# A change to a kernel

A Trainium2 kernel in raw Bass. Each change is traced through the code before it is run; then its result is given, and at the end why.

## The inputs

From the reference program:

~~~python
D_MODEL = 1024
BATCH = 1
SEQ = 1024
DEPTH = 1
CHUNK = 64
Q_BLOCK = 128
EPS = 1e-6
N_BRANCHES = 4
BRANCH_WIDTH = D_MODEL // 4
HEADS = 4
HEAD_DIM = BRANCH_WIDTH // HEADS
D_FF = 4 * D_MODEL
DN_DK = HEAD_DIM
DN_DV = HEAD_DIM
CONV_K = 4
MLA_NOPE = HEAD_DIM
MLA_ROPE = HEAD_DIM // 2
MLA_V = HEAD_DIM
MLA_Q_LORA = D_MODEL // 4
MLA_KV_LORA = D_MODEL // 8
ROPE_THETA = 10000.0
GLA_DK = HEAD_DIM // 2
GLA_DV = HEAD_DIM
GLA_RANK = 16
GLA_TAU = 16.0
FOX_DH = HEAD_DIM
IN_SIZES = (
    HEADS * (2 * DN_DK + DN_DV), HEADS * DN_DV, HEADS, HEADS,
    MLA_Q_LORA, MLA_KV_LORA, MLA_ROPE,
    HEADS * GLA_DK, HEADS * GLA_DK, HEADS * GLA_DV, HEADS * GLA_DV, GLA_RANK,
    HEADS * FOX_DH, HEADS * FOX_DH, HEADS * FOX_DH, HEADS,
)
IN_WIDTH = sum(IN_SIZES)
CTX_LEN = 256
GRID_W = 64
N_MIXERS = 4
BRANCH_W = D_MODEL // 2
MIX_W = N_MIXERS * BRANCH_W
HEAD_DIM_2 = 64
N_HEADS_A = BRANCH_W // HEAD_DIM_2
A_CONV = 4
RG_C = 8.0
B_CONV = 3
C_CONV = 31
N_IN_SLOTS = 11
def setup_inputs(seed=0):
    out = dict(first_inputs(seed))
    for name, value in second_inputs(seed + 1).items():
        if name != "x":
            out[name + "_2"] = value
    return out
def setup_inputs(seed=0):
    import zlib
    import numpy as np
    out = dict(_drawn_inputs(seed))
    spreads = {}
    factors = {'mla_q_norm': 5.526,
     'mla_kv_norm': 3.896,
     'ctx_2': 46.04,
     'mod_b_2': 3.359,
     'norm_g_2': 4.476,
     'a_br_2': 59.477,
     'a_bi_2': 42.465,
     'c_ln_g_2': 174.918,
     'c_ln_b_2': 200.0,
     'c_pw_b_2': 200.0,
     'd_b_2': 37.552,
     'd_scale_2': 8.0,
     'gla_gate_bias': 5.248,
     'c_ctx_2': 8.0}
    for name, (base, spread) in spreads.items():
        noise = np.random.default_rng([zlib.crc32(name.encode()), seed]).standard_normal(out[name].shape)
        drawn = base * np.exp(spread * noise) if base else spread * noise
        out[name] = jnp.asarray(drawn.astype(out[name].dtype))
    for name, factor in factors.items():
        out[name] = (out[name] * factor).astype(out[name].dtype)
    return out
~~~

## The kernel

This version passes the check below. Parts that the changes do not touch are left out, as marked.

~~~python
from contextlib import ExitStack
import numpy as np
import concourse.bass as bass
from concourse import mybir
F32 = mybir.dt.float32
F32R = mybir.dt.float32r
ALU = mybir.AluOpType
ACT = mybir.ActivationFunctionType
AX_X = mybir.AxisListType.X
P = 128
S = 1024
D = 1024
# ... lines 13 to 28 left out
        self.c, self.engine, self.sem, self.base = c, engine, c.steps[engine], c.base[engine]
# ... lines 30 to 43 left out
    def value(self, name, k=None, i=0):
        return i * self.n + (self.base + self.place(name, k))
# ... lines 46 to 295 left out
class EarlyGates:
# ... lines 297 to 411 left out
    def sp_program(self, sp):
# ... lines 413 to 417 left out
        for u in range(self.n):
# ... lines 419 to 424 left out
            elif self.following:
                source, first, kt = self.following
                sp.wait_ge(c.low_ready, self.u0 + u + 1)
                sp.dma_start(c.raw[:, s, 0:kt * P],
                             source[first + u + 2 - self.n]).then_inc(c.loaded[s], 16)
# ... lines 430 to 488 left out
        pes = Steps(c, "pe", [("turned", BLK)])
# ... lines 490 to 712 left out
        pes = Steps(c, "pe", [("turned", 4)])
# ... lines 714 to 763 left out
    pes = Steps(c, "pe", [("turned", 4)])
# ... lines 765 to 825 left out
        pes = Steps(c, "pe", ["sums", ("spread", 4), ("turned", 2)])
# ... lines 827 to 1010 left out
        pes = Steps(c, "pe", [("kk", 4), "tok"]
                    + sum([[(f"a_inverse{n}", 2)]
                           + ([carried["pe"][n]] if n < 5 else [])
                           + ([(f"grow{n}", 2)] if n < 5 else []) + [(f"grow_turned{n}", 2)]
                           for n in levels], []) + [("uw", 4)])
# ... lines 1016 to 1356 left out
        pes = Steps(c, "pe", ["read0", "add0", "read1", "add1"])
# ... lines 1358 to 1416 left out
        pes = Steps(c, "pe", ["gate"])
# ... lines 1418 to 1507 left out
        pes = Steps(c, "pe", ["attn", "turned", "kv0", "kv1", "read0", "read1", "out"])
# ... lines 1509 to 1631 left out
        pes = Steps(c, "pe", [("sums", 2), ("k", 2), ("q", HEADS), ("v", 4)])
# ... lines 1633 to 1782 left out
        pes = Steps(c, "pe", [("spread", HEADS)])
# ... lines 1784 to 1867 left out
        pes, act = Steps(c, "pe", pe_spec), Steps(c, "act", act_spec)
# ... lines 1869 to 2051 left out
        pes, act = Steps(c, "pe", pe_spec), Steps(c, "act", act_spec)
# ... lines 2053 to 2261 left out
def split(nc, c, src, dst, wait=None, meanwhile=None):
# ... lines 2263 to 2288 left out
        self.nc, self.c, self.tiles, self.dst, self.wait = nc, c, tiles, dst, wait
# ... lines 2290 to 2324 left out
HIDDEN_PAIRS = 16
PLAIN_PAIRS = 2
ROW_PAIRS = 4
SEVEN = (2, 5, 1, 6, 7, 3, 4)
QUARTERS = KT // 2
# ... lines 2330 to 2334 left out
BACK_PAIRS = KT // 2
BACK_THIRDS = (HIDDEN_PAIRS - ROW_PAIRS) // QUARTERS
def mlp(nc, c, t, h, y, u_parts):
    with ExitStack() as ctx:
# ... lines 2339 to 2342 left out
        into_pairs = list(range(first_pair, HIDDEN_PAIRS))
        n_into = 7 * len(into_pairs)
        n_back = 7 * BACK_PAIRS * BACK_THIRDS
        n_all = n_into + n_back
        kept_pairs = HIDDEN_PAIRS - ROW_PAIRS
        def into_at(m):
            return first_pair + m // 7, m % 7
        def into_place(pair, k):
            return 7 * (pair - first_pair) + k
        def back_at(m):
            g, third = divmod(m - n_into, BACK_THIRDS)
            return g // BACK_PAIRS, g % BACK_PAIRS, third
        def back_place(turn, pair, third):
            return n_into + (turn * BACK_PAIRS + pair) * BACK_THIRDS + third
        def product_of(m):
# ... lines 2358 to 2360 left out
            return n_into + turn * BACK_PAIRS + pair, SEVEN[turn]
# ... lines 2362 to 2366 left out
        def quarter(tile, n, x, ks=slice(0, QUARTERS)):
            kh, half = n // 2, n % 2
            return tile[:, kh * QUARTERS + ks.start:kh * QUARTERS + ks.stop, x,
                        half * HALF:(half + 1) * HALF]
        right_of = {2: (h, 0), 5: (h, 3), 1: (u_parts, 0), 6: (u_parts, 1), 7: (u_parts, 2),
                    3: (u_parts, 3), 4: (h, 2)}
        back_quarters = [[(h, 1), (h, 0), (h, 3)], [(u_parts, 0), (u_parts, 1), (u_parts, 2)]]
# ... lines 2374 to 2384 left out
        halves_split = [(third, n) for third in range(BACK_THIRDS) for n in range(2)]
        early_high = {into_place(15, 1): (0, 0), into_place(15, 2): (0, 1),
                      into_place(15, 4): (1, 0), into_place(15, 5): (1, 1),
                      into_place(15, 6): (2, 0), n_into: (2, 1)}
        split_high, split_low = {}, {}
        for m, (third, n) in early_high.items():
            split_high[m] = (0, third, n)
            split_low[m + 1] = (0, third, n)
        for turn in range(6):
            for third, n in halves_split:
                m = back_place(turn, third + 1, n)
                split_high[m] = (turn + 1, third, n)
                split_low[m + 1] = (turn + 1, third, n)
        rows_high = {back_place(6, 0, 0) + 3 + k: k for k in range(KT)}
# ... lines 2399 to 2402 left out
        def sums_in(m):
# ... lines 2404 to 2409 left out
            if pair - 1 >= kept_pairs:
# ... lines 2411 to 2414 left out
        def copies_spec(m):
# ... lines 2416 to 2418 left out
            ends = m < n_into or back_at(m)[2] == BACK_THIRDS - 1
            return [(f"copied{g}", 2)] if ends and kind in COPIED else []
        def sums_spec(m):
            if m < 0:
                return []
            g, kind = product_of(m)
            ends = m < n_into or back_at(m)[2] == BACK_THIRDS - 1
            return [(f"summed{g}", len(SUMMED[kind]))] if ends and kind in SUMMED else []
        def finished_pair(m):
            pair, k = (HIDDEN_PAIRS, m - n_into) if m >= n_into else into_at(m)
            return (pair - 1, k) if k in (1, 2) else (None, None)
        a_spec = ["slice_high0", "unit_high2", "relu0_0", "slice_high1", "square0_0",
                  "unit_high3", "relu0_1", "square0_1", "slice_high2", "slice_high3", "high0",
                  "high1", "last_high"]
        v_spec = [f"{n}0" for n in ("plain", "s1_", "s67_", "s3_", "slice_low")] + ["unit_low2"]
        v_spec += [f"{n}1" for n in ("plain", "s1_", "s67_", "s3_")] + ["unit_low3", "slice_low1"]
        v_spec += [f"{n}2" for n in ("plain", "s1_", "s67_", "s3_", "slice_low")]
        v_spec += [f"w12_{first_pair}", f"w5_{first_pair}"]
        v_spec += [f"{n}3" for n in ("plain", "s1_", "s67_", "s3_", "slice_low")]
        v_spec += ["low0", "plain_b", "plain_a", "plain_last", "low1"]
        for m in range(n_all + 1):
            a_spec += high_spec(m + 2) + copies_spec(m - 1)
            v_spec += sums_spec(m - 1)
            pair, k = finished_pair(m)
            if k == 1:
                a_spec += [f"relu{pair}_{r}" for r in (1, 0)]
            elif k == 2:
                a_spec += [f"square{pair}_{r}" for r in (1, 0)]
            if m < n_into:
                pair, k = into_at(m)
                if k == 0:
                    v_spec += [f"w67_{pair}"]
                if pair + 1 < HIDDEN_PAIRS and k == 4:
                    v_spec += [f"w12_{pair + 1}"]
                if pair + 1 < HIDDEN_PAIRS and k == 5:
                    v_spec += [f"w5_{pair + 1}"]
            later = m + 3
            if n_into <= later < n_all and ADDED[product_of(later)[1]][1] is not None:
                v_spec += [f"weights_added{later}"]
            if m + 2 < n_all:
                v_spec += [f"low{m + 2}"]
            if m == 1:
                v_spec += ["last_low"]
            if m < n_into:
                v_spec += [f"sum{pair_}_{i}" for pair_, i in sums_in(m)]
            if m in split_high:
                a_spec += ["split_high{}_{}_{}".format(*split_high[m])]
            if m in split_low:
                v_spec += ["split_low{}_{}_{}".format(*split_low[m])]
            if m in rows_high:
                a_spec += [f"rows_high{rows_high[m]}"]
            if m in rows_low:
                v_spec += [f"rows_low{rows_low[m]}"]
        act, vecs = Steps(c, "act", a_spec), Steps(c, "vec", v_spec)
        pes = Steps(c, "pe", [f"plain{n}" for n in range(4)] + [f"m{m}" for m in range(n_all)])
        u0, l0 = c.units, list(c.loads)
        assert c.ahead == (t["w_mlp"].tensor.name, 0, KT)
        c.ahead = (t["w_mlp_rows"].tensor.name, 0, KT)
        c.units += 2
        c.loads = [n + 1 for n in l0]
        pair_loaded = [c.sem(f"hidden_pair_loaded_{n}") for n in range(2)]
        back_loaded = [c.sem(f"back_weights_loaded_{n}") for n in range(4)]
        quarter_loaded = [c.sem(f"hidden_quarter_loaded_{n}") for n in range(BACK_THIRDS)]
        rows_loaded = [c.sem(f"hidden_rows_loaded_{n}") for n in range(2)]
        pair_stored = [c.sem(f"hidden_pair_stored_{n}") for n in range(2)]
        sum_stored = [c.sem(f"hidden_sum_stored_{n}") for n in range(4)]
        plain_pieces = ((0, 1), (1, 1), (1, 0), (0, 0))
        place_of = {kind: n for n, kind in enumerate(SEVEN)}
        def stored_sum(pair, i):
            return 5 * pair + i
        def evacuated(eng, m):
            g, kind = product_of(m)
            if kind in COPIED:
                eng.wait_ge(act.sem, act.value(f"copied{g}"))
            else:
                eng.wait_ge(vecs.sem, vecs.value(f"summed{g}"))
        def products_end(m):
            return m if m < n_into else m + BACK_THIRDS - 1 - back_at(m)[2]
        with nc.Block() as block:
            @block.sync
            def _(sp):
                def load_pair(pair):
# ... lines 2501 to 2512 stand in the diff
                    a, b, _ = ADDED[SEVEN[turn]]
                    source = t["w_mlp_back"][pair, third]
                    if b is None:
                        sp.dma_start(raw_ring[n][:, 0:HALF], source[a]).then_inc(back_loaded[n], 16)
                    else:
                        sp.dma_start(raw_ring[n].rearrange("p (b n) -> p b n", b=2),
                                     source[a:b + 1:b - a].rearrange("b p n -> p b n")).then_inc(
                                         back_loaded[n], 16)
                load_pair(1)
                load_pair(2)
                sp.wait_ge(vecs.sem, vecs.value("unit_low3"))
                load_pair(3)
                for m in range(n_all):
                    if m < n_into:
                        pair, k = into_at(m)
# ... lines 2528 to 2549 stand in the diff
                                sp.wait_ge(pair_stored[n], 16 * HIDDEN_PAIRS)
                        if m in rows_high or m + 1 in rows_high:
                            pass
                        for k in range(KT):
                            if m == back_place(6, 0, 0) + k:
                                sp.dma_start(u_parts[:, k, 1, :].bitcast(F32),
                                             t["hidden_rows"][k]).then_inc(rows_loaded[k % 2], 16)
                    q = m + 5
                    if n_into <= q < n_all:
                        before = q - 4
                        if before >= n_into:
                            sp.wait_ge(vecs.sem, vecs.value(f"low{before}"))
                        else:
                            sp.wait_ge(vecs.sem, vecs.value(
                                f"low{into_place(14 if q < n_into + 2 else 15, 6)}"))
                        load_back(q)
                for s in range(2):
                    sp.wait_ge(vecs.sem, vecs.value(f"low{n_all - 4 + s}"))
# ... lines 2568 to 2575 stand in the diff
                            pool.dma_start(t["hidden_rows"][2 * (pair - kept_pairs) + r],
                                           hidden_row(pair, r)).then_inc(stored, 16)
                        continue
                    for kind, r in ((5, 1), (2, 0)):
                        pool.wait_ge(act.sem, act.value(f"square{pair}_{r}"))
                        pool.dma_start(t["hidden_sums"][place_of[kind]][pair],
                                       hidden_half(pair, r, r)).then_inc(stored, 16)
                    for i, (kind, *_) in enumerate(SUMS):
                        n = stored_sum(pair, i)
# ... lines 2585 to 2590 stand in the diff
                    a.wait_ge(vecs.sem, vecs.value(f"s3_{j}"))
                    nc.scalar.copy(u_parts[:, j::QUARTERS, 0, :], quarter_sums).then_inc(
                        act.step(f"slice_high{j}"), 1)
                def unit_high(u):
                    a.wait_ge(pair_loaded[1], 32)
                    a.wait_ge(c.unit_done, u0 + u - 1)
                    nc.scalar.copy(c.parts[:, u % 2, 0, 0:D], raw_2[:, u % 2, :]).then_inc(
                        act.step(f"unit_high{u}"), 1)
                def relu(pair, r):
                    row = hidden_row(pair, r)
                    if pair == 0:
                        a.wait_ge(c.unit_done, u0 + r + 1)
                        source = c.banks(2 * r)
                    elif pair < PLAIN_PAIRS:
                        a.wait_ge(pes.sem, pes.value("plain2" if r else "plain3"))
                        source = c.banks(4 + 2 * r)
                    else:
                        a.wait_ge(vecs.sem, vecs.value(
                            f"summed{into_place(pair, 6 if True else 5)}"))
                        source = row
                    nc.scalar.activation(row, source, ACT.Relu).then_inc(
                        act.step(f"relu{pair}_{r}"), 1)
                def square(pair, r):
                    row = hidden_row(pair, r)
                    a.wait_ge(act.sem, act.value(f"relu{pair}_{r}"))
                    nc.scalar.activation(row, row, ACT.Square).then_inc(
                        act.step(f"square{pair}_{r}"), 1)
                def weights_of(m):
                    if m < n_into:
                        pair, k = into_at(m)
                        kind = SEVEN[k]
                        raw = pair_raw[pair % 2]
                        if kind in (3, 4):
                            a.wait_ge(pair_loaded[pair % 2], 32 * (pair // 2 + pair % 2))
                            return raw[:, kind - 3, columns(kind - 3)]
                        a.wait_ge(vecs.sem, vecs.value(
                            f"w{'12' if kind < 3 else '5' if kind == 5 else '67'}_{pair}"))
                        return added[:, {1: 0, 2: 1, 5: 2, 6: 3, 7: 4}[kind], :]
                    n = (m - n_into) % 4
                    if ADDED[product_of(m)[1]][1] is not None:
                        a.wait_ge(vecs.sem, vecs.value(f"weights_added{m}"))
                    else:
                        a.wait_ge(back_loaded[n], 16 * ((m - n_into) // 4 + 1))
                    return raw_ring[n][:, 0:HALF]
                def high(m):
                    source = weights_of(m)
                    before = f"m{m - 4}" if m >= 4 else {0: "plain2", 1: "plain1", 2: "plain3",
                                                         3: "plain0"}[m]
                    a.wait_ge(pes.sem, pes.value(before))
                    nc.scalar.copy(part(m, 0), source).then_inc(act.step(f"high{m}"), 1)
                def copies(m):
                    g, kind = product_of(m)
                    a.wait_ge(pes.sem, pes.value(f"m{m}"))
                    for n, (r, half, sign) in enumerate(COPIED[kind]):
                        if m < n_into:
                            pair = into_at(m)[0]
                            to = hidden_half(pair, r, half)
                            if n == 0 and kind == SEVEN[0]:
                                a.wait_ge(pair_stored[pair % 2], 32 * (pair // 2))
                                if pair - 2 < kept_pairs:
                                    a.wait_ge(vecs.sem, vecs.value(f"sum{pair - 2}_4"))
                        else:
                            pair = back_at(m)[1]
                            to = back_half(pair, r, half)
                            if n == 0 and kind == SEVEN[0] and pair < 2:
                                a.wait_ge(pair_stored[pair], 16 * HIDDEN_PAIRS)
                            if n == 0 and kind == SEVEN[0] and pair == 2:
                                for q in range(4):
                                    a.wait_ge(sum_stored[q], 16 * (5 * kept_pairs // 4))
                        nc.scalar.activation(to, c.psum[:, bank(m), :], ACT.Copy,
                                             scale=sign).then_inc(act.step(f"copied{g}"), 1)
                def split_quarter(turn, third, n):
                    tile, q = back_quarters[turn % 2][third]
                    ks = slice(2 * n, 2 * n + 2)
                    a.wait_ge(quarter_loaded[third], 16 * (turn + 1))
                    nc.scalar.copy(quarter(tile, q, 0, ks), quarter(tile, q, 1, ks).bitcast(F32)
                                   ).then_inc(act.step(f"split_high{turn}_{third}_{n}"), 1)
                a.wait_ge(c.scratch_stored, c.stored)
                slice_high(0)
                unit_high(2)
# ... lines 2671 to 2682 left out
                nc.scalar.copy(h[:, QUARTERS:, 0, 0:HALF],
                               plain_tiles.rearrange("p k (n s) -> p (k n) s", n=2)).then_inc(
                                   act.step("last_high"), 1)
                for m in range(n_all + 1):
# ... lines 2687 to 2697 left out
                    if m in split_high:
                        split_quarter(*split_high[m])
# ... lines 2700 to 2708 left out
            def _(v):
# ... lines 2710 to 2714 left out
                def slice_sums(j):
# ... lines 2716 to 2718 left out
                    tt(plain_tiles, h[:, j::QUARTERS, 0, :].bitcast(F32),
                       h[:, j::QUARTERS, 1, :].bitcast(F32), ALU.add).then_inc(
# ... lines 2721 to 2728 left out
                def slice_low(j):
                    v.wait_ge(act.sem, act.value(f"slice_high{j}"))
                    done(f"s3_{j}")
                    tt(u_parts[:, j::QUARTERS, 1, :], quarter_sums,
                       u_parts[:, j::QUARTERS, 0, :].bitcast(F32), ALU.subtract).then_inc(
# ... lines 2734 to 2744 left out
                def add_12(pair):
                    raw = pair_raw[pair % 2]
                    loaded(pair)
                    if pair > first_pair:
                        done(f"low{into_place(pair - 1, 2)}")
# ... lines 2750 to 2752 left out
                def add_5(pair):
                    raw = pair_raw[pair % 2]
                    if pair > first_pair:
                        done(f"low{into_place(pair - 1, 1)}")
                    tt(added[:, 2, :], raw[:, 0, 0:HALF], raw[:, 0, HALF:D], ALU.add).then_inc(
                        vecs.step(f"w5_{pair}"), 1)
                def add_67(pair):
                    raw = pair_raw[pair % 2]
                    if pair > first_pair:
                        done(f"low{into_place(pair - 1, 4)}")
# ... lines 2763 to 2788 left out
                def sums(m):
                    g, kind = product_of(m)
                    v.wait_ge(pes.sem, pes.value(f"m{m}"))
                    for r, half, sign in SUMMED[kind]:
                        if m < n_into:
                            pair = into_at(m)[0]
                            to = hidden_half(pair, r, half)
                            first = into_place(pair, 0)
# ... lines 2797 to 2800 left out
                        if kind == 1:
                            v.wait_ge(act.sem, act.value(
                                f"copied{first + (1 if m < n_into else BACK_PAIRS)}"))
                        else:
                            ahead = SEVEN[SEVEN.index(kind) - 1]
                            step = 1 if m < n_into else BACK_PAIRS
# ... lines 2807 to 2810 left out
                def add_hidden(pair, i):
# ... lines 2812 to 2815 left out
                    if n >= 4:
                        v.wait_ge(sum_stored[n % 4], 16 * (n // 4))
# ... lines 2818 to 2820 left out
                def split_quarter(turn, third, n):
                    tile, q = back_quarters[turn % 2][third]
                    ks = slice(2 * n, 2 * n + 2)
                    v.wait_ge(act.sem, act.value(f"split_high{turn}_{third}_{n}"))
                    tt(quarter(tile, q, 1, ks), quarter(tile, q, 1, ks).bitcast(F32),
                       quarter(tile, q, 0, ks).bitcast(F32), ALU.subtract).then_inc(
                           vecs.step(f"split_low{turn}_{third}_{n}"), 1)
# ... lines 2828 to 2842 left out
                tt(x4, h[:, QUARTERS:, 0, 0:HALF].bitcast(F32),
                   h[:, QUARTERS:, 1, 0:HALF].bitcast(F32), ALU.add).then_inc(
                       vecs.step("plain_b"), 1)
                done("slice_low3")
                tt(s4, h[:, 0:QUARTERS, 0, 0:HALF].bitcast(F32),
                   h[:, 0:QUARTERS, 1, 0:HALF].bitcast(F32), ALU.add).then_inc(
# ... lines 2849 to 2852 left out
                for m in range(n_all + 1):
                    if sums_spec(m - 1):
                        sums(m - 1)
                    if m < n_into:
# ... lines 2857 to 2859 left out
                        if pair + 1 < HIDDEN_PAIRS and k == 4:
                            add_12(pair + 1)
                        if pair + 1 < HIDDEN_PAIRS and k == 5:
# ... lines 2863 to 2868 left out
                    if m == 1:
                        v.wait_ge(act.sem, act.value("last_high"))
                        tt(h[:, QUARTERS:, 1, 0:HALF], x4, h[:, QUARTERS:, 0, 0:HALF].bitcast(F32),
# ... lines 2872 to 2887 left out
            def _(p):
# ... lines 2889 to 2898 left out
                def plain(n):
                    r, kh = plain_pieces[n]
                    for j in range(QUARTERS):
                        k = QUARTERS * kh + j
                        for q, (wp, xp) in enumerate(((0, 0), (0, 1), (1, 0))):
                            for half in range(2):
                                last = nc.tensor.matmul(
# ... lines 2906 to 2909 left out
                                    stop=(kh == 0 and j == QUARTERS - 1 and q == 2))
                    last.then_inc(pes.step(f"plain{n}"), 1)
                def multiply(m, tile, n, first, end):
                    w = [part(m, x) for x in range(2)]
                    moving = [quarter(tile, n, x) for x in range(2)]
                    for j in range(QUARTERS):
                        for q, (wp, xp) in enumerate(((0, 0), (0, 1), (1, 0))):
                            last = nc.tensor.matmul(c.psum[:, bank(m), :],
                                                    w[wp][:, j * P:(j + 1) * P], moving[xp][:, j, :],
                                                    start=(first and j == 0 and q == 0),
                                                    stop=(end and j == QUARTERS - 1 and q == 2))
                    last.then_inc(pes.step(f"m{m}"), 1)
                def bank_free(m):
                    g = product_of(m)[0]
                    if g >= 8:
                        if g - 8 < n_into:
                            evacuated(p, g - 8)
                        else:
                            evacuated(p, n_into + (g - 8 - n_into) * BACK_THIRDS)
# ... lines 2929 to 2939 left out
                for m in range(n_all):
# ... lines 2941 to 2948 left out
                    else:
                        turn, pair, third = back_at(m)
                        if pair == 0:
                            p.wait_ge(vecs.sem, vecs.value(f"split_low{turn}_{third}_1"))
                        if third == 0:
                            bank_free(m)
                        tile, n = back_quarters[turn % 2][third]
                        multiply(m, tile, n, third == 0, third == BACK_THIRDS - 1)
        for n in (act, vecs, pes):
            n.end()
def mlp_rows(nc, c, t, y, w, hidden, times, plus):
    with ExitStack() as ctx:
# ... lines 2961 to 2969 left out
        source = t["w_mlp_rows"]
        assert c.ahead == (source.tensor.name, 0, KT)
# ... lines 2972 to 2997 left out
        pes = Steps(c, "pe", order + [f"turn{BLK - 1}"])
# ... lines 2999 to 3011 left out
        with nc.Block() as block:
            @block.sync
            def _(sp):
                for k in range(2, 6):
                    sp.dma_start(raw_weights(k), source[k]).then_inc(w_loaded[k - 2], 16)
                for k in range(6, KT):
                    sp.wait_ge(c.low_ready, u0 + k - 6 + 1)
                    sp.dma_start(raw_weights(k), source[k]).then_inc(c.loaded[k % 2], 16)
# ... lines 3020 to 3099 left out
            def _(v):
                tt, stt = nc.vector.tensor_tensor, nc.vector.scalar_tensor_tensor
                def low(u, to, source, high):
                    v.wait_ge(c.high_ready, u0 + u + 1)
                    tt(to, source, high.bitcast(F32), ALU.subtract).then_inc(c.low_ready, 1)
# ... lines 3105 to 3226 left out
def merged_rows(nc, c, t, rows, h):
    merged = rows
    with ExitStack() as ctx:
# ... lines 3230 to 3254 left out
        pes = Steps(c, "pe", [f"turned{b}" for b in range(BLK - 2)] + ["parts_free"]
                    + [f"turned{b}" for b in range(BLK - 2, BLK)])
# ... lines 3257 to 3266 left out
        with nc.Block() as block:
# ... lines 3268 to 3327 left out
            def _(v):
                tt, stt = nc.vector.tensor_tensor, nc.vector.scalar_tensor_tensor
                def low(u, to, source, high):
                    v.wait_ge(c.high_ready, u0 + u + 1)
                    tt(to, source, high.bitcast(F32), ALU.subtract).then_inc(c.low_ready, 1)
# ... lines 3333 to 3425 left out
def project_and_recur(nc, c, t, h, y, mod_times, mod_plus):
    with ExitStack() as ctx:
# ... lines 3428 to 3450 left out
        before = dict(zip(groups[1:], groups))
# ... lines 3452 to 3473 left out
        pes = Steps(c, "pe", ["ctx_turned"] + [f"{kind}{n}" for n in tag for kind in ("r", "ig")])
# ... lines 3475 to 3477 left out
        sum_stored = [c.sem(f"lru_sum_stored_{x}") for x in range(2)]
# ... lines 3479 to 3486 left out
        def store_sums(pool):
            for p in range(2):
                for x in range(2):
                    pool.wait_ge(vecs.sem, vecs.value(f"out{p}{x}"))
                    pool.dma_start(t["cat"][2 * p + x], ys[:, x, :]).then_inc(sum_stored[x], 16)
            for x in range(2):
                pool.wait_ge(sum_stored[x], 32)
# ... lines 3494 to 3614 left out
        def vec_program(v):
# ... lines 3616 to 3652 left out
            def scans(g, x):
# ... lines 3654 to 3669 left out
                if d == 0 and p:
                    v.wait_ge(sum_stored[x], 16)
# ... lines 3672 to 3850 left out
        pes = Steps(c, "pe", ["mean", "variance"])
# ... lines 3852 to 3977 left out
        self.pes = Steps(c, "pe", [("product", MIX)])
# ... lines 3979 to 4088 left out
def out_rows(nc, c, t, y, tiles, parts, pooling, ctx, gate):
# ... lines 4090 to 4096 left out
    source = t["w_out_rows"]
    assert c.ahead == (source.tensor.name, MIX, KT)
# ... lines 4099 to 4114 left out
    pes = Steps(c, "pe", ["gate_row"] + [f"own{b}" for b in blocks])
# ... lines 4116 to 4130 left out
    with nc.Block() as block:
        @block.sync
        def _(sp):
            def load(i):
                sp.dma_start(raw_weights(i), source[ks[i]]).then_inc(raw_loaded[i - 2], 16)
# ... lines 4136 to 4272 left out
def build(nc, t):
    with ExitStack() as ctx:
        c = Core(nc, ctx)
        scratch = {"x_mid": [P, BLK, D], "x_second": [P, BLK, D],
                   "cat": [4 * MIX, P, S], "gate": [32, P, S],
                   "dn_rows": [2, 6, S], "dn_log_decay": [HEADS, S],
                   "hidden_sums": [7, HIDDEN_PAIRS - ROW_PAIRS, P, HALF],
# ... lines 4280 to 4351 left out
        for pair in range(2):
# ... lines 4353 to 4387 left out
def lay_out(inputs):
# ... lines 4389 to 4403 left out
    kept = D * 4 * (HIDDEN_PAIRS - ROW_PAIRS) // HIDDEN_PAIRS
    back_units = back[:kept].reshape(BACK_THIRDS, QUARTERS, 2, P, BACK_PAIRS, 2, P)
    out["w_mlp_back"] = back_units.transpose(4, 0, 5, 2, 3, 1, 6).reshape(
        BACK_PAIRS, BACK_THIRDS, 4, P, QUARTERS * P)
# ... lines 4408 to 4475 left out
~~~

## The check

Each version is built for the chip and then run in the instruction-level simulator with its race detector on. The run must end, and the outputs must be finite and agree with the reference within bounds. A version can fail by a data race, a semaphore race, a deadlock, NaN or inf, wrong values, a read of memory that it has not written, or a refusal by the build. The simulator fills memory that was never written with NaN and refuses most reads of bytes that still belong to an earlier tile. The race detector takes semaphore waits and drains, with what follows from them, as order. Queue order serves between TensorE's matmuls and transposes, except in the row-tile case below; on another engine it does not order a compute instruction's write after an earlier compute instruction's read, whatever the distance. It also counts as data races, when nothing orders them, two engines on one PSUM bank and 32-partition quadrant, reads included; two matmuls from different row tiles of one tiling mode into one bank and quadrant; and two Pool instructions in which different Q7 cores both read or both write the same 16 partitions, the cores being counted from each operand's start partition. A wait on an engine's compute instruction covers its earlier compute instructions. Most reads of SBUF or PSUM bytes last written under another tensor's name are refused, padding included.

## Change 1, to the kernel above

~~~diff
--- before.py
+++ after.py
@@ -2501,12 +2501,6 @@
                     for r in range(2):
                         sp.dma_start(pair_raw[pair % 2][:, r, :], t["w_mlp"][2 * pair + r]).then_inc(
                             pair_loaded[pair % 2], 16)
-                def load_quarter(turn, third):
-                    tile, n = back_quarters[turn % 2][third]
-                    source = t["hidden_sums"][turn][third * QUARTERS:(third + 1) * QUARTERS]
-                    sp.dma_start(quarter(tile, n, 1).bitcast(F32),
-                                 source.rearrange("j p n -> p j n")).then_inc(
-                                     quarter_loaded[third], 16)
                 def load_back(m):
                     turn, pair, third = back_at(m)
                     n = (m - n_into) % 4
@@ -2528,22 +2522,8 @@
                         if k == 5 and pair + 2 < HIDDEN_PAIRS:
                             sp.wait_ge(vecs.sem, vecs.value(f"low{into_place(pair, 6)}"))
                             load_pair(pair + 2)
-                        if pair == HIDDEN_PAIRS - 1 and k < BACK_THIRDS:
-                            sp.wait_ge(pes.sem, pes.value(f"m{m - 1 if k else m - 7}"))
-                            if k == 0:
-                                for n in range(2):
-                                    sp.wait_ge(pair_stored[n], 16 * kept_pairs)
-                                for n in range(4):
-                                    sp.wait_ge(sum_stored[n], 16 * (5 * kept_pairs // 4))
-                            load_quarter(0, k)
                     else:
                         turn, pair, third = back_at(m)
-                        if turn < 6 and pair == 0 and third == 0:
-                            for n in range(BACK_THIRDS):
-                                sp.wait_ge(pes.sem, pes.value(
-                                    f"m{back_place(turn - 1, BACK_PAIRS - 1, n)}" if turn else
-                                    f"m{into_place(15, 2 + n)}"))
-                                load_quarter(turn + 1, n)
                         if turn == 6 and pair == 0 and third == 0:
                             sp.wait_ge(pes.sem, pes.value(f"m{m - 1}"))
                             for n in range(2):
@@ -2568,8 +2548,23 @@
                     sp.dma_start(c.raw[:, s, 0:D], t["w_mlp_rows"][s]).then_inc(c.loaded[s], 16)
             @block.gpsimd
             def _(pool):
+                def load_quarter(turn, third):
+                    tile, n = back_quarters[turn % 2][third]
+                    source = t["hidden_sums"][turn][third * QUARTERS:(third + 1) * QUARTERS]
+                    pool.dma_start(quarter(tile, n, 1).bitcast(F32),
+                                 source.rearrange("j p n -> p j n")).then_inc(
+                                     quarter_loaded[third], 16)
                 for pair in range(HIDDEN_PAIRS):
                     stored = pair_stored[pair % 2]
+                    if pair == HIDDEN_PAIRS - 2:
+                        for n in range(2):
+                            pool.wait_ge(pair_stored[n], 16 * kept_pairs)
+                        for n in range(4):
+                            pool.wait_ge(sum_stored[n], 16 * (5 * kept_pairs // 4))
+                        for k in range(BACK_THIRDS):
+                            pool.wait_ge(pes.sem, pes.value(
+                                f"m{into_place(pair + 1, k - 1) if k else into_place(pair, 6)}"))
+                            load_quarter(0, k)
                     if pair >= kept_pairs:
                         for r in (1, 0):
                             pool.wait_ge(act.sem, act.value(f"square{pair}_{r}"))
@@ -2585,6 +2580,12 @@
                         pool.wait_ge(vecs.sem, vecs.value(f"sum{pair}_{i}"))
                         pool.dma_start(t["hidden_sums"][place_of[kind]][pair],
                                        ring[:, n % 4, :]).then_inc(sum_stored[n % 4], 16)
+                for turn in range(6):
+                    for n in range(BACK_THIRDS):
+                        pool.wait_ge(pes.sem, pes.value(
+                            f"m{back_place(turn - 1, BACK_PAIRS - 1, n)}" if turn else
+                            f"m{into_place(HIDDEN_PAIRS - 1, 2 + n)}"))
+                        load_quarter(turn + 1, n)
             @block.scalar
             def _(a):
                 def slice_high(j):
~~~

### Trace

1. Hunks in order.
- Hunk 1: `load_quarter` leaves the sync block. It writes `quarter(tile, n, 1)` of `h` or `u_parts`, reads `hidden_sums`, increments `quarter_loaded[third]`.
- Hunk 2: the sync loop loses the turn 0 loads, with waits on `pes`, `pair_stored`, `sum_stored`, and the loads of turns 1 to 6, with waits on `pes`.
- Hunk 3: `load_quarter` is defined on `pool`; the turn 0 loads stand at the top of trip `pair == HIDDEN_PAIRS - 2`, before that pair's stores.
- Hunk 4: the loads of turns 1 to 6 follow the pool's pair loop.

2. Constants. `early_high` needs three thirds: `BACK_THIRDS` = 12 // `QUARTERS` = 3, so `QUARTERS` = 4, `KT` = 8, `BACK_PAIRS` = 4, `kept_pairs` = 12. The line setting `first_pair` is left out; `PLAIN_PAIRS = 2` and `relu` give 2. Then `n_into` = 98, `into_place(14, k)` = 84 + k, `into_place(15, k)` = 91 + k, `back_place(turn, pair, third)` = 98 + 12·turn + 3·pair + third.

3. Operand legality. Destination is `.bitcast(F32)` SBUF, source is DRAM scratch, the access patterns are unchanged. No PSUM, no transpose. The Trainium skill, "DMA: Bandwidth & Descriptors", allows plain copies from GpSimd and has all 16 engines post the increment there. Each load is 128 partitions × 4 runs of `HALF` elements, 512 runs. `quarter_loaded` now has the pool as its only incrementer. Legal on the printed lines.

4. Turn 0 waits, old against new. Old, at pair 15: k=0, m=91, waits `m84`; k=1 waits `m91`; k=2 waits `m92`. New, with pair = 14: k=0 waits `into_place(14, 6)` = `m90`; k=1 `into_place(15, 0)` = `m91`; k=2 `m92`. Does each cover the last reader of the overwritten quarter? Targets are (h,1), (h,0), (h,3). `right_of[2]` = (h,0), last read by product 91; `right_of[5]` = (h,3), last read by 92; (h,1) is in no `right_of` entry. `m90` is later than `m84`, and a wait on an engine's compute instruction covers its earlier compute instructions. All three are covered.

5. Store waits. `pair_stored[n] >= 192`: pairs 0 to 11 give six pairs × 32 = 192 each. At the top of trip 14 the pool has also issued pairs 12 and 13, so can their increments fill the count? Pool issues pair 12's store after `square12_r`; ACT passed `pair_stored[0] >= 32 * (12 // 2)` = 192 in `copies` of pair 12 before that, and 192 for pair 13 on `pair_stored[1]`. So 192 was reached by pairs 0 to 11 alone before any later increment. `sum_stored[n] >= 16 * 15` = 240 is the final total of 60 stores over four semaphores. These cover `hidden_sums[0]`, read at turn 0.

6. Can the pool's new waits at trip 14 form a cycle? Pool needs `m92` before storing pair 14. What needs pair 14's or 15's stores? In `copies`, pair 15 (m=91) waits `pair_stored[1] >= 32 * 7` = 224: pairs 1 to 13, issued on earlier trips. Pair 14 waits 224 on `pair_stored[0]`: pairs 0 to 12. The waits for `16 * HIDDEN_PAIRS` = 256 come in the back phase, first at the end of product 98 to 100. Products up to 92 need `high`, `low` and `bank_free`, from ACT iterations up to about m=90 and evacuations of g−8; `split_high` first appears at m=92, after `high92` (iteration 90). `m92` is reachable without the pool, so no cycle here.

7. ACT and turn 0. `split_high` at m=92, 93 waits `quarter_loaded[0] >= 16` (after `m90`); m=95, 96 third 1 (after `m91`); m=97, 98 third 2 (after `m92`). The pool reaches trip 14 after `square13_r`, at m=93−7=86. All loads are issued in time. Then stores: `square14` at m=93; `square15` at m = `n_into` + 2 = 100, by `finished_pair`.

8. Turn 1 loads now follow the store of pair 15, hence `square15_0` in ACT iteration m=100. ACT first waits on `quarter_loaded[0] >= 32` at `back_place(0, 1, 0)` = 101, after iteration 100. Does anything in ACT iterations up to 100 need turn 1? `split_high` keys up to 100 are 92 to 98, all turn 0. `copies(100)` in iteration 101 waits `pair_stored[0] >= 256` (pair 14 stored), `copies(103)` needs pair 15 stored; the pool issues both before its load loop. PE turn 1 starts at m=110. The order is acyclic, only later than before.

9. Turn 1 overwrite. Waits `m93`, `m94`, `m95` for (u_parts,0..2), read by kinds 1, 6, 7 at k=2, 3, 4: identical to the removed waits. Is the increment to 32 ordered after the waits for 16? Old: by the SP queue's history. New: the pool waited on `square15_0` (ACT iteration 100), which follows `split_high0_2_1` (iteration 98) and all turn 0 waits. Ordered.

10. Later turns. Loop turn=1 loads turn 2 into (h,1),(h,0),(h,3), waiting `back_place(0, 3, n)` = 107, 108, 109: last turn 0 readers. Increment to 48: is ACT's wait for 32 behind it? Third 0: `split_high1_0_*` at m=101, 102; `high107` is in ACT iteration 105 and `m107` depends on it, so ordered. Third 1: splits at 104, 105; `m108` follows `high108` in iteration 106. Third 2: splits at 107, 108; `m109` follows `high109`, in iteration 107, which by `a_spec` precedes the splits of 107 and 108. So the pool's `m109` wait does not order that increment after those waits.

11. Did removed context close this on SP? Old SP issued the turn 2 loads at m=110 after the same `m109` wait and, from iteration 109, `low{q-4}` = `low110`, in DVE iteration 108. There `low110` precedes `split_low` of m=108, but it needs `high110` (ACT iteration 108, after the split of 107, before the split of 108). So SP was ordered after the first wait for 32 on third 2. That wait had passed, so the turn 1 DMA was complete before the turn 2 DMA was issued. The pool holds no such link: its turn 1 third 2 load is issued after `square15`, and the turn 2 third 2 load waits only `m107` to `m109`. `m109` depends on ACT up to `high109` and DVE up to `low109` (iteration 107), whose earlier `split_low` at 106 is third 1. No chain shows the turn 1 third 2 DMA complete. Both may be in flight on `quarter_loaded[2]`; the Trainium skill, "DMA: Bandwidth & Descriptors", warns that a later DMA's early increments can fill such a count. The same shape repeats at every turn: turn 6's load waits `m157`, the split of turn 5 third 2 sits at 155.

12. Could PE's `bank_free` add the link? `m107` to `m109` is g=101, waiting evacuation of g−8 = 93, far earlier. PE lines 2941 to 2948 are left out, but belong to the other branch or the `low` wait. No link on the printed lines.

13. Removed SP waits otherwise: later SP writes (`load_back`, `hidden_rows` loads) keep their own waits; line 2547 area still waits `m{m-1}` and 256.

14. Weighing. No build refusal or deadlock shows. The wait `quarter_loaded[2] >= 32` at ACT m=107 can be met by mixed increments of two unordered DMAs, first at turn 2's issue. The data race on (u_parts,2) would only follow from it. The forecast is a semaphore race; a detector lenient on same-queue DMAs is the route to a pass.

Verdict before the run: it fails with a semaphore race (chance of passing: 22 in 100).

### Result

The version failed with a semaphore race.

~~~text
SemaphoreRace: Pool (I-12318) increments semaphore 164:hidden_quarter_loaded_2 from 32 to 48 and is not ordered after Activation (I-12967)'s wait for it >= 32, which can be met by Pool (I-12312) (incremented it to 32) and also by this update: on hardware the wait may pass after either.
~~~

## Trying a fix

Step 11 found this fault. I-12312 is the turn 1 load of third 2, I-12318 the turn 2 load, and I-12967 a turn 1 `split_quarter` wait in ACT. The pool needs ACT's `split_high{turn}_{n}_1` before each next load; the same wait serves every turn and third.

~~~diff
--- before.py
+++ after.py
@@ -2586,4 +2586,5 @@
                             f"m{back_place(turn - 1, BACK_PAIRS - 1, n)}" if turn else
                             f"m{into_place(HIDDEN_PAIRS - 1, 2 + n)}"))
+                        pool.wait_ge(act.sem, act.value(f"split_high{turn}_{n}_1"))
                         load_quarter(turn + 1, n)
             @block.scalar
~~~

Both ACT waits for a load precede `split_high{turn}_{n}_1`, so the next increment of that semaphore now follows them. The split needs only the load already issued: for turn 1, third 2 it stands in iteration 108, and nothing up to there needs turn 2, so no cycle forms. The overwrite stays covered by the PE waits. The remaining risk is a second fault from the move, hidden behind this message or resting on left-out lines. Chance of passing: 88 in 100.

The patched version passed the check.

The run confirms that the added wait closes the semaphore race and that no second fault shows in the check; the patched version was not run on a chip. It cures the fault, and the loads stay on the pool. The cause's "The pool needs" it "before each next load" is too wide: steps 9 and 10 show order already at turn 1's loads and at turn 2's thirds 0 and 1. There the wait adds none.

## Why change 1 failed

The rule for DMA increments on one semaphore: one that a wait did not count must be ordered after that wait or after the increments it counted; `m109` gives neither. In the passing kernel the sync queue had likely been protected by `low110`, waited before `load_back(114)`: it follows `high110` (lines left out), which follows the split at 107, so the earlier count was complete.

On a chip, by the Trainium skill, "DMA: Bandwidth & Descriptors", the split could read stale data if the turn 1 load lags (not run).

The trace in hindsight. Steps 10 and 11 decided it. Step 11 is also right in "turn 6's load waits `m157`, the split of turn 5 third 2 sits at 155": with the loop index turn=5 the load of third 2 waits `back_place(4, 3, 2)` = 157, and the turn 5 splits sit at 155 and 156. Steps 2, 11 (`low` following `high`) and 12 rested on left-out lines. The result settles step 14's doubt: same-queue DMAs on the pool got no leniency. Step 9's "Old: by the SP queue's history" is not shown for third 2: the last `low` wait of the sync queue before its turn 1 loads is `low98`, whose `high98` stands in ACT iteration 96, ahead of the splits at 97 and 98. What ordered that increment in the passing kernel is not settled by the printed lines; its account of the pool does not depend on this.

To carry over. When a repeated load moves to another queue, check for each reuse of its semaphore that the new queue is ordered after the consumer's wait for the previous count, or after the increments which that wait counted, since unrelated waits on the old queue may have supplied that order.
